# A change to a kernel

A Trainium2 kernel in Tile. Each change is traced through the code before it is run; then its result is given, and at the end why.

## The inputs

From the reference program:

~~~python
D_MODEL = 1024
BATCH = 1
SEQ = 1024
DEPTH = 1
N_HEADS = 8
N_KV_HEADS = 2
HEAD_DIM = 64
ATTN_WIDTH = N_HEADS * HEAD_DIM
KV_WIDTH = N_KV_HEADS * HEAD_DIM
WINDOW = 128
ATTN_BLOCK = 128
CONV_CH = 512
CONV_WIDTH = 31
Q_END = ATTN_WIDTH
K_END = Q_END + KV_WIDTH
V_END = K_END + KV_WIDTH
CONV_END = V_END + 2 * CONV_CH
IN_WIDTH = CONV_END + 2 * D_MODEL
N_EXPERTS = 32
TOP_K = 4
D_EXPERT = D_MODEL
SWIGLU_ALPHA = 1.702
SWIGLU_LIMIT = 7.0
MOE_BLOCK = 128
LN_EPS = 1e-5
DEEPNORM_ALPHA = (2 * DEPTH) ** 0.25
DEEPNORM_BETA = (8 * DEPTH) ** -0.25
kernel_name = "hybrid_swa_sink_conformer_moe_deepnorm"
_drawn_inputs = setup_inputs
def setup_inputs(seed: int = 0) -> dict:
    key = jax.random.key(seed)
    ks = jax.random.split(key, 24)
    def nrm(k, shape, scale):
        return jax.random.normal(k, shape, jnp.float32) * scale
    x = nrm(ks[0], (BATCH, SEQ, D_MODEL), 1.0)
    col_scale = jnp.ones((IN_WIDTH,), jnp.float32).at[K_END:V_END].set(DEEPNORM_BETA)
    w_in = nrm(ks[1], (DEPTH, D_MODEL, IN_WIDTH), D_MODEL ** -0.5) * col_scale
    b_in = nrm(ks[2], (DEPTH, IN_WIDTH), 0.02)
    attn_sinks = nrm(ks[3], (DEPTH, N_HEADS), 0.5)
    w_attn_br = nrm(ks[4], (DEPTH, ATTN_WIDTH, D_MODEL), ATTN_WIDTH ** -0.5 * DEEPNORM_BETA)
    conv_w = nrm(ks[5], (DEPTH, CONV_WIDTH, CONV_CH), CONV_WIDTH ** -0.5)
    conv_b = nrm(ks[6], (DEPTH, CONV_CH), 0.02)
    conv_ln_g = 1.0 + nrm(ks[7], (DEPTH, CONV_CH), 0.02)
    conv_ln_b = nrm(ks[8], (DEPTH, CONV_CH), 0.02)
    w_conv_br = nrm(ks[9], (DEPTH, CONV_CH, D_MODEL), CONV_CH ** -0.5 * DEEPNORM_BETA)
    b_conv_br = nrm(ks[10], (DEPTH, D_MODEL), 0.02)
    w_o = nrm(ks[11], (DEPTH, D_MODEL, D_MODEL), D_MODEL ** -0.5 * DEEPNORM_BETA)
    ln1_g = 1.0 + nrm(ks[12], (DEPTH, D_MODEL), 0.02)
    ln1_b = nrm(ks[13], (DEPTH, D_MODEL), 0.02)
    w_router = nrm(ks[14], (DEPTH, D_MODEL, N_EXPERTS), D_MODEL ** -0.5)
    b_router = nrm(ks[15], (DEPTH, N_EXPERTS), 0.01)
    w_up = nrm(ks[16], (DEPTH, N_EXPERTS, D_MODEL, 2 * D_EXPERT), D_MODEL ** -0.5)
    b_up = nrm(ks[17], (DEPTH, N_EXPERTS, 2 * D_EXPERT), 0.02)
    w_down = nrm(ks[18], (DEPTH, N_EXPERTS, D_EXPERT, D_MODEL), D_EXPERT ** -0.5 * DEEPNORM_BETA)
    b_down = nrm(ks[19], (DEPTH, N_EXPERTS, D_MODEL), 0.02)
    ln2_g = 1.0 + nrm(ks[20], (DEPTH, D_MODEL), 0.02)
    ln2_b = nrm(ks[21], (DEPTH, D_MODEL), 0.02)
    return {"x": x, "w_in": w_in, "b_in": b_in, "attn_sinks": attn_sinks, "w_attn_br": w_attn_br,
            "conv_w": conv_w, "conv_b": conv_b, "conv_ln_g": conv_ln_g, "conv_ln_b": conv_ln_b,
            "w_conv_br": w_conv_br, "b_conv_br": b_conv_br, "w_o": w_o, "ln1_g": ln1_g, "ln1_b": ln1_b,
            "w_router": w_router, "b_router": b_router, "w_up": w_up, "b_up": b_up,
            "w_down": w_down, "b_down": b_down, "ln2_g": ln2_g, "ln2_b": ln2_b}
def setup_inputs(seed=0):
    import zlib
    import numpy as np
    out = dict(_drawn_inputs(seed))
    spreads = {}
    factors = {'b_in': 5.049,
     'attn_sinks': 8.0,
     'conv_b': 5.464,
     'conv_ln_g': 7.29,
     'conv_ln_b': 8.0,
     'b_conv_br': 3.73,
     'b_router': 4.316,
     'b_up': 8.0,
     'b_down': 6.532,
     'ln2_g': 2.951,
     'ln2_b': 2.749}
    for name, (base, spread) in spreads.items():
        noise = np.random.default_rng([zlib.crc32(name.encode()), seed]).standard_normal(out[name].shape)
        drawn = base * np.exp(spread * noise) if base else spread * noise
        out[name] = jnp.asarray(drawn.astype(out[name].dtype))
    for name, factor in factors.items():
        out[name] = (out[name] * factor).astype(out[name].dtype)
    return out
~~~

## The kernel

This version passes the check below. Parts that the changes do not touch are left out, as marked.

~~~python
import math
from contextlib import ExitStack
import concourse.bass as bass
import concourse.tile as tile
from concourse import mybir
from concourse.masks import make_identity
from concourse._compat import with_exitstack
F32 = mybir.dt.float32
F32R = mybir.dt.float32r
BF16 = mybir.dt.bfloat16
I32 = mybir.dt.int32
U32 = mybir.dt.uint32
# ... lines 13 to 17 left out
P = 128
S = 1024
D = 1024
NB = 8
KC = 8
NE = 32
TOPK = 4
# ... lines 25 to 30 left out
LIM = 7.0
SWA = 1.702
SIGC = float(1.0 / (1.0 + math.exp(-SWA * LIM)))
NPX = 64
NSL = 24
COLS = 6
LNK = 0
SPL = (1, 0)
FIRST = 3
NORD = 7
MID = 16
T_AT, RT, LOG, SEL = (18, 22), 2, 6, 9
TQ = 9
TA, TB, TC, TD, TE = 0, 2, 3, 7, 2
# ... lines 45 to 54 stand in the diff
                              conv_w, conv_b, conv_ln_g, conv_ln_b, w_conv_br, b_conv_br, w_o, ln1_g,
                              ln1_b, w_router, b_router, w_up, b_up, w_down, b_down, ln2_g, ln2_b, out):
    nc = tc.nc
    x, w_in, b_in = x[0], w_in[0], b_in
    w_attn_br, w_conv_br, w_o = w_attn_br[0], w_conv_br[0], w_o[0]
    conv_w, w_router = conv_w[0], w_router[0]
    w_up, b_up, w_down, b_down = w_up[0], b_up[0], w_down[0], b_down[0]
    out = out[0]
    const = ctx.enter_context(tc.tile_pool(name="const", bufs=1))
    dram = ctx.enter_context(tc.tile_pool(name="dram", bufs=1, space=DRAM))
    ident = const.tile([P, P], F32, name="ident")
    make_identity(nc, ident)
    eps_t = const.tile([P, 1], F32, name="eps_t")
    nc.vector.memset(eps_t, EPS)
    hd = dram.tile([S + P, D], F32, name="hd")
    yd = dram.tile([S + P, D], F32, name="yd")
    bud = {w: dram.tile([NE, 2 * D], F32, name=f"bud{w}") for w in (P, 32)}
    xti = dram.tile([P, 2], I32, name="xti")
    tab = dram.tile([NE * TR, 2], F32, name="tab")
    def split(hi, lo, src):
        nc.scalar.activation(hi, src, AF.Copy)
        nc.vector.tensor_tensor(lo, src, hi.bitcast(F32), op=ALU.subtract)
    def mm3(o, ah, al, bh, bl, start, stop):
        nc.tensor.matmul(o, ah, bh, start=start, stop=False)
        nc.tensor.matmul(o, ah, bl, start=False, stop=False)
        nc.tensor.matmul(o, al, bh, start=False, stop=stop)
    def acc(name):
        return ps.tile([P, 512], F32, name=name, tag="acc", bufs=5)
# ... lines 83 to 101 stand in the diff
            self.aT = {}
            self.ys = {}
            self.brow = {}
        def t(self, tag, name, shape, dt=F32, bufs=2):
            return mo.tile(list(shape), dt, name=f"{self.pfx}{name}", tag=tag, bufs=bufs)
        def fetch(self, row=None):
# ... lines 108 to 120 stand in the diff
            w = self.blocks[i][0]
            xg = self.xg[i] = self.t("xg", f"xg{i}", [P, D], bufs=XG)
            nc.gpsimd.indirect_dma_start(out=xg[:w, :], out_offset=None, in_=hd[:, :],
# ... lines 124 to 134 stand in the diff
                    nc.tensor.transpose(t[:, k * w:(k + 1) * w], self.xg[i][:w, (k0 + k) * P:(k0 + k + 1) * P],
                                        ident[:w, :w])
                tv = t[:, :n * w].rearrange("p (k t) -> p k t", k=n)
                if len(self.x[i]) == 2:
                    split(self.x[i][0][:, k0:k0 + n, :], self.x[i][1][:, k0:k0 + n, :], tv)
                else:
                    nc.scalar.activation(self.x[i][0][:, k0:k0 + n, :], tv, AF.Copy)
        def load(self, s):
            ev = self.ev()
            self.raw[s], self.held[s] = [], []
            for h in range(2):
                raw = self.wslot(s, f"w{s}{h}")
                if s < 8:
                    v, k = s // 4, 2 * (s % 4) + h
                    src = w_up[bass.ds(ev, 1), k * P:(k + 1) * P, v * S:(v + 1) * S]
                else:
                    src = w_down[bass.ds(ev, 1), (s - 8) * 256:(s - 7) * 256, :].rearrange(
                        "e (p j) n -> p (e j) n", j=2)[:, h, :]
                nc.sync.dma_start(raw, src)
                self.raw[s].append(raw)
        def wslot(self, s, name, dt=F32):
            early = [j for j in wfree if (j in wraw) == (name[0] == "w")]
            i = early[0] if early else wfree[0]
            wfree.remove(i)
            wraw.discard(i)
            self.held[s].append(i)
            return mo.tile([P, D], dt, name=f"{self.pfx}{name}", tag=f"W{i}", bufs=1)
        def split_w(self, s, h):
            if self.split:
                hi = self.wslot(s, f"h{s}{h}", F32R)
                lo = self.wslot(s, f"l{s}{h}", F32R)
                split(hi, lo, self.raw[s][h])
                if not self.keep:
                    wraw.add(self.held[s][0])
                    wfree.append(self.held[s].pop(0))
# ... lines 170 to 181 stand in the diff
                        "e (g n) -> e g n", g=ng)
                    for g in range(ng):
                        nc.gpsimd.dma_start(bg[g * w:(g + 1) * w], src[:, g].to_broadcast([w, 8 * w]))
        def bias_of(self, u):
            if u in self.brow:
# ... lines 187 to 215 stand in the diff
                            for g in range(ng):
                                if s < 8 and w == 32:
                                    rhs = b.rearrange("p (a f b t) -> p a b f t", a=2, b=2, t=2)[:, g // 2, g % 2]
                                else:
                                    rhs = b[:, g * 8 * w:(g + 1) * 8 * w]
                                nc.tensor.matmul(self.acc[i][0][g * w:(g + 1) * w, :8 * w], a[:, k, :], rhs,
# ... lines 222 to 280 stand in the diff
        wctx = ExitStack()
        wp = wctx.enter_context(tc.tile_pool(name="wp", bufs=2))
        ps = dctx.enter_context(tc.tile_pool(name="ps", bufs=1, space=PSUM))
        dctx.enter_context(tc.manual_schedule())
        def slot(tag, name, dt=F32, shape=(P, S)):
            return dn.tile(list(shape), dt, name=name, tag=tag)
        def mmps(name):
            return ps.tile([P, 512], F32, name=name, tag="mm", bufs=3)
        def tmp(name, shape=(P, S)):
            return wp.tile(list(shape), F32, name=name, tag="tmp", bufs=4)
        XH = [slot(f"X{k}", f"xh{k}", F32R) for k in range(KC)]
        XL = [slot(f"X{8 + k}", f"xl{k}", F32R) for k in range(KC)]
        halves = [slice(0, 512), slice(512, 1024)]
        class Unit:
            def __init__(self, name, srcs, nk, y, post):
                self.name, self.srcs, self.nk, self.y, self.post_of = name, srcs, nk, y, post
            def load(self):
                self.raw = wp.tile([P, self.nk, P], F32, name="wraw" + self.name, tag="wraw", bufs=2)
                for dst, src in self.srcs:
                    nc.sync.dma_start(self.raw[dst], src)
            def split(self):
                self.wh = wp.tile([P, self.nk, P], F32R, name="wh" + self.name, tag="wh")
                self.wl = wp.tile([P, self.nk, P], F32R, name="wl" + self.name, tag="wl")
                split(self.wh, self.wl, self.raw)
# ... lines 305 to 315 left out
        def in_cols(*cols):
            n = P // len(cols)
            return [((slice(None), slice(None), slice(i * n, (i + 1) * n)),
                     w_in[:, c0:c0 + n].rearrange("(k p) n -> p k n", p=P)) for i, c0 in enumerate(cols)]
        U = []
        xin = []
        def load_x(b):
            t = slot(f"O{b}", f"xin{b}")
            nc.sync.dma_start(t, x[b * P:(b + 1) * P, :])
            xin.append(t)
        QM = dn.tile([P, KC, S], F32, name="qkv", tag="QM")
# ... lines 327 to 341 left out
        def post_q(c):
            def post(h, sl, t):
                nc.scalar.activation(Q[c][:, sl], t, AF.Identity, bias=bq[:, c:c + 1])
            return post
        def post_k(h, sl, t):
            nc.scalar.activation(KT[:, sl], t, AF.Identity, bias=bin_c(4))
        vf = []
        def post_v(h, sl, t):
            if h == 0:
                vf.append(tmp("v"))
            nc.scalar.activation(vf[0][:, sl], t, AF.Identity, bias=bin_c(5))
        A, SG = [], {}
        def post_ug(c):
            def post(h, sl, t):
                if h == 0:
                    SG[c] = tmp(f"sg{c}")
                nc.scalar.activation(SG[c][:, sl], t, AF.Sigmoid, bias=bin_c(10 + c))
# ... lines 359 to 364 left out
        GT, M, GB = {}, [], {}
        def post_ga(c):
            def post(h, sl, t):
                if h == 0:
                    GT[c] = tmp(f"gt{c}")
                nc.scalar.activation(GT[c][:, sl], t, AF.Sigmoid, bias=bin_c(14 + c))
            return post
        def post_ya(c):
            def post(h, sl, t):
                if not M:
                    M.append(dn.tile([P, KC, S], F32, name="merged", tag="QM"))
                nc.vector.tensor_tensor(M[0][:, c, sl], t, GT[c][:, sl], op=ALU.mult)
            return post
        def post_gb(c):
            def post(h, sl, t):
                if h == 0:
                    GB[c] = slot(f"O{c}", f"gb{c}")
                nc.scalar.activation(GB[c][:, sl], t, AF.Sigmoid, bias=bin_c(22 + c))
# ... lines 383 to 390 left out
        cols = lambda c: slice(c * P, (c + 1) * P)
        U.append(Unit("uk", in_cols(Q_END), KC, X, post_k))
        U.append(Unit("uvv", in_cols(K_END), KC, X, post_v))
        for c in range(4):
            U.append(Unit(f"ug{c}", in_cols(V_END + 512 + c * P), KC, X, post_ug(c)))
            U.append(Unit(f"uv{c}", in_cols(V_END + c * P), KC, X, post_uv(c)))
            if c == 0:
                for q in range(4):
                    U.append(Unit(f"uq{q}", in_cols(q * 64, (q + 4) * 64), KC, X, post_q(q)))
        ga = [Unit(f"ga{c}", in_cols(C_END + c * P), KC, X, post_ga(c)) for c in range(KC)]
        for c in range(KC):
            ya = Unit(f"ya{c}", [(slice(g * 64, (g + 1) * 64), w_attn_br[g * 256:(g + 1) * 256, cols(c)]
# ... lines 403 to 405 left out
        for c in range(KC):
            U.append(Unit(f"gb{c}", in_cols(C_END + D + c * P), KC, X, post_gb(c)))
        for c in range(KC):
            U.append(Unit(f"yb{c}", [(slice(None), w_conv_br[:, cols(c)].rearrange("(c p) n -> p c n", p=P))], 4,
                          lambda: (ZH, ZL), post_yb(c)))
        def ahead(i):
            if i + 2 < len(U):
                U[i + 2].load()
            if i + 1 < len(U):
                U[i + 1].split()
# ... lines 416 to 438 left out
        for c in range(4):
            a = slot(f"A{c}", f"a{c}", shape=(P, PAD + S))
            nc.gpsimd.memset(a[:, :PAD], 0.0)
            A.append(a)
# ... lines 443 to 450 left out
        for t in (hd, yd):
# ... lines 452 to 460 left out
        nc.vector.tensor_copy(swap[:, 0:64], ident[:, 64:128])
        nc.vector.tensor_copy(swap[:, 64:128], ident[:, 0:64])
        def columns():
            t = ps.tile([P, 512], F32, name="pcol_ps", tag="o", bufs=1)
            nc.tensor.transpose(t[:, :50], prow, ident[:50, :50])
            nc.vector.tensor_copy(pcol, t[:, :50])
            t = ps.tile([P, 512], F32, name="cw_ps", tag="pt", bufs=2)
            for c in range(4):
                nc.tensor.transpose(t[:, c * CW:(c + 1) * CW], cwr[:, c * P:(c + 1) * P], ident[:CW, :CW])
# ... lines 470 to 478 left out
        for q in range(2):
            qs = slice(q * 256, (q + 1) * 256)
            ts = [ps.tile([P, 2, 256], F32, name=f"xT0{q}{j}", tag=tag, bufs=n)
                  for j, (tag, n) in enumerate(banks[4 * q:4 * q + 4])]
            for i in range(2):
                for k in range(KC):
                    nc.tensor.transpose(ts[k // 2][:, k % 2, i * P:(i + 1) * P], xin[2 * q + i][:, k * P:(k + 1) * P],
                                        ident)
            for j in range(4):
                for k in (2 * j, 2 * j + 1):
                    nc.scalar.activation(XH[k][:, qs], ts[j][:, k % 2, :], AF.Copy)
# ... lines 490 to 492 left out
                if q == SPL[0] and j == SPL[1]:
                    U[0].split()
        U[0].mm(0, {COLS: columns})
        for k in range(KC):
            t = ps.tile([P, 512], F32, name=f"xT1{k}", tag=("s", "pt")[k % 2], bufs=2)
            for i in range(4):
                nc.tensor.transpose(t[:, i * P:(i + 1) * P], xin[4 + i][:, k * P:(k + 1) * P], ident)
            split(XH[k][:, halves[1]], XL[k][:, halves[1]], t)
# ... lines 501 to 507 left out
        def conv_taps():
            for c in range(4):
                C.append(slot(f"C{c}", f"c{c}"))
# ... lines 511 to 530 left out
        def keys(b):
            k0 = max(b - 1, 0) * P
            return k0, (b + 1) * P - k0
        def scores(b, cs=(0, 2)):
            k0, W = keys(b)
# ... lines 536 to 542 left out
            for c0 in cs:
                t = [ps.tile([P, 2, 256], F32, name=f"s{b}{c0}{g}", tag="s", bufs=2) for g in range(2)]
                for c in range(2):
                    for g in range(2):
                        gs = slice(g * 64, (g + 1) * 64)
                        nc.tensor.matmul(t[g][:, c, :W], Q[c0 + c][gs, b * P:(b + 1) * P], KT[gs, k0:k0 + W],
# ... lines 549 to 553 left out
        def softmax(b):
            k0, W = keys(b)
            mx, nm, es, dsum = [wp.tile([P, 8], F32, name=f"{n}{b}", tag=n) for n in ("mx", "nm", "es", "dsum")]
            for j in range(2):
                nc.vector.tensor_reduce(mx[:, 4 * j:4 * j + 4], SC[b][j][:, :, :W], axis=AX.X, op=ALU.max)
# ... lines 559 to 563 left out
            for j in range(8):
                nc.scalar.activation(sc[j][:, :W], sc[j][:, :W], AF.Exp, bias=nm[:, j:j + 1],
                                     accum_out=dsum[:, j:j + 1])
            DS[b] = es, dsum
        def normalise(b):
            k0, W = keys(b)
# ... lines 570 to 574 left out
        class Values:
            def __init__(self, b):
                self.b = b
                self.k0, W = keys(b)
                self.nk = W // P
                self.ot = ps.tile([P, 512], F32, name=f"o{b}", tag="o", bufs=1)
                self.js = [(kc, g) for kc in range(self.nk) for g in range(2)]
            def pT(self, j):
                if j < len(self.js):
                    kc, g = self.js[j]
                    pt = ps.tile([P, 512], F32, name=f"pt{self.b}{kc}{g}", tag="pt", bufs=2)
                    for c in range(4):
                        nc.tensor.transpose(pt[:, c * P:(c + 1) * P], SC[self.b][2 * c + g][:, kc * P:(kc + 1) * P],
                                            ident)
                    nc.scalar.activation(PT[j], pt, AF.Copy)
            def pv(self, j):
                for kc, g in self.js[j:j + 2]:
                    nc.tensor.matmul(self.ot[g * 64:(g + 1) * 64, :], VT[:, self.k0 // P + kc, g * 64:(g + 1) * 64],
                                     PT[j + g], start=kc == 0, stop=kc == self.nk - 1)
            def hooks(self):
                steps = (lambda: self.pT(0), lambda: self.pT(1), lambda: self.pT(2),
                         lambda: (self.pT(3), self.pv(0)), lambda: self.pv(2))
                return dict(zip(V_AT, steps))
            def split(self):
                for c in range(4):
                    nc.scalar.activation(OH[c][:, cols(self.b)], self.ot[:, cols(c)], AF.Copy)
# ... lines 601 to 606 left out
        for h in range(2):
            t = ps.tile([P, 512], F32, name=f"vT{h}", tag="pt", bufs=2)
            for i in range(4):
                nc.tensor.transpose(t[:, i * P:(i + 1) * P], vf[0][:, (4 * h + i) * P:(4 * h + i + 1) * P], ident)
            nc.scalar.activation(VT[:, 4 * h:4 * h + 4, :], t.rearrange("p (b d) -> p b d", b=4), AF.Copy)
        for b in range(NB + 1):
# ... lines 613 to 620 left out
            U[i].mm(1, dict(zip(S_AT, (lambda: scores(b + 1, (0,)), lambda: scores(b + 1, (2,)))))
# ... lines 622 to 625 left out
            if b:
                v.split()
# ... lines 628 to 632 left out
        wide = {}
        def ln_sums():
            taps(4 * CW)
            sm = wide["s"] = tmp("csum")
# ... lines 637 to 640 left out
        def parts(n):
            wide[n, "h"], wide[n, "l"] = slot("O6", f"{n}h", F32R), slot("O7", f"{n}l", F32R)
            src = wide[n] if n == "s" else wide["q", 0]
            split(wide[n, "h"], wide[n, "l"], src)
        def ln_total(n, key, name):
            for h, sl in enumerate(halves):
                t = ps.tile([P, 512], F32, name=f"{name}{h}", tag="s", bufs=2)
                nc.tensor.matmul(t, onesr, wide[n, "h"][:, sl], start=True, stop=False)
                nc.tensor.matmul(t, onesr, wide[n, "l"][:, sl], start=False, stop=True)
                wide[key, h] = t
        def ln_center():
            for h, sl in enumerate(halves):
                for c in range(4):
                    nc.vector.tensor_tensor(C[c][:, sl], C[c][:, sl], wide["m", h], op=ALU.subtract)
        def ln_squares():
            for c in range(4):
                sq = wide["q", c] = tmp(f"sq{c}")
                nc.scalar.activation(sq, C[c], AF.Square)
        def ln_sumsq():
            sm = wide["q", 0]
            for c in range(1, 4):
                nc.vector.tensor_tensor(sm, sm, wide["q", c], op=ALU.add)
            parts("v")
        def ln_rstd():
            rs = wide["r"] = tmp("rs")
            for h, sl in enumerate(halves):
                nc.scalar.activation(rs[:, sl], wide["v", h], AF.Sqrt, bias=eps_t)
# ... lines 668 to 670 left out
        def swish(c):
            g_, b_ = pcol[:, 34 + c:35 + c], pcol[:, 38 + c:39 + c]
            sg = tmp(f"zs{c}")
            nc.scalar.activation(sg, C[c], AF.Sigmoid, bias=b_, scale=g_)
            z = tmp(f"z{c}")
            nc.vector.tensor_scalar(z, C[c], g_, b_, op0=ALU.mult, op1=ALU.add)
            nc.vector.tensor_tensor(z, z, sg, op=ALU.mult)
            zh, zl = slot(f"A{c}", f"zh{c}", F32R), slot(f"C{c}", f"zl{c}", F32R)
            split(zh, zl, z)
            ZH.append(zh)
            ZL.append(zl)
# ... lines 682 to 688 left out
        def load_wo(k):
            wraws[k] = wp.tile([P, D], F32, name=f"wo{k}", tag="tmp", bufs=4)
# ... lines 691 to 695 left out
        def split_wo(k):
            wh, wl = slot(f"X{k}", f"woh{k}", F32R), slot(f"X{8 + k}", f"wol{k}", F32R)
            split(wh, wl, wraws.pop(k))
            WH.append(wh)
            WL.append(wl)
# ... lines 701 to 711 left out
        for c in range(KC):
            i = 38 + c
            ahead(i)
            if c + 2 < KC:
# ... lines 716 to 725 left out
        M = M[0]
        wctx.close()
        wp = dctx.enter_context(tc.tile_pool(name="wp2", bufs=2, reuse_waits="tile"))
        rt = ctx.enter_context(tc.tile_pool(name="rt", bufs=1, side="right", reuse_waits="tile"))
        LG = []
        for i, ap in enumerate((ln1_g, ln1_b)):
            row = slot(f"C{i}", f"lrow{i}", shape=(1, D))
# ... lines 733 to 735 left out
            LG.append(bc)
# ... lines 737 to 744 left out
        for g in range(4):
            nc.gpsimd.memset(g32[g * 32:(g + 1) * 32], float(g))
            nc.gpsimd.memset(g64[g * 32:(g + 1) * 32], float(g // 2))
        before = rt.tile([P, P], BF16, name="before")
        nc.gpsimd.memset(before, 1.0)
        nc.gpsimd.affine_select(before, before, pattern=[[1, P]], compare_op=ALU.is_gt, fill=0.0, base=0,
                                channel_multiplier=-1)
        onesb = rt.tile([P, P], BF16, name="onesb")
        nc.gpsimd.memset(onesb, 1.0)
        IDX = (rt.tile([P, NE, 4, 2], F32, name="slt"), rt.tile([P, NE, 4], I32, name="gi"),
               rt.tile([P, NE, 4], I32, name="si"))
        REC = wp.tile([P, NB, TOPK, 2], F32, name="rec", tag="rec", bufs=1)
        for b in range(NB):
            nc.gpsimd.tensor_scalar(REC[:, b, :, 0], prt.to_broadcast([P, TOPK]), float(b * P), None, op0=ALU.add)
        ids = rt.tile([1, NE], I32, name="ids")
# ... lines 760 to 768 stand in the diff
            nc.gpsimd.tensor_tensor(id4, id4, ident[:, g * NE:(g + 1) * NE], op=ALU.add)
        ida = wp.tile([P, P], F32, name="ida", tag="ida", bufs=1)
        nc.gpsimd.tensor_scalar(ida, ident, ALPHA, None, op0=ALU.mult)
        wr = slot("C2", "wr", shape=(P, KC, NE))
        nc.sync.dma_start(wr, w_router.rearrange("(k p) e -> p k e", p=P))
        brow = wp.tile([1, NE], F32, name="brow0", tag="brow0", bufs=1)
        nc.sync.dma_start(brow, b_router)
        brt = slot("A2", "brt", shape=(P, NE))
        nc.gpsimd.partition_broadcast(brt, brow)
        bdr, bd = slot("O4", "bdr"), slot("O7", "bd", F32R)
        for g in range(3):
            nc.sync.dma_start(bdr[g * NE:(g + 1) * NE, :], b_down)
        MSK = slot("A3", "MSK", BF16, (P, NB, NE))
        CM = wp.tile([P, NB + 1, NE], BF16, name="CM", tag="CM", bufs=1)
        RGT = slot("C3", "RGT", F32R, (P, NB, P))
        MS, ST, RG, WO, YB, DST = {}, {}, {}, {}, {}, {}
        def wo_split(b):
            MS[b] = tuple(wp.tile([P, KC, P], F32R, name=f"m{a}{b}", tag=f"w{a}") for a in "hl")
            split(MS[b][0], MS[b][1], M[:, :, b * P:(b + 1) * P])
        def wo_mm(b, h, mid={}):
# ... lines 789 to 791 left out
            for ml, W in ((MS[b][0], WH), (MS[b][0], WL), (MS[b][1], WH)):
                for k in range(KC):
                    nc.tensor.matmul(t, ml[:, k, :], W[k][:, sl], start=n == 0, stop=n == 3 * KC - 1)
# ... lines 795 to 804 left out
        def ln1(b, mid=None):
# ... lines 806 to 809 left out
            nc.scalar.activation(rstd, mv[:, 1:2], AF.Sqrt, bias=eps_t)
# ... lines 811 to 820 left out
        def route_T(b, is_=range(2)):
            if 0 in is_:
                HT[b] = slot(f"O{2 + b % 2}", f"hT{b}", shape=(P, KC, P))
            hT = HT[b]
            for i in is_:
                t = ps.tile([P, 512], F32, name=f"hTp{b}{i}", tag="s", bufs=2)
                for k in range(4):
                    nc.tensor.transpose(t[:, k * P:(k + 1) * P], HB[b][:, (4 * i + k) * P:(4 * i + k + 1) * P], ident)
                nc.scalar.activation(hT[:, 4 * i:4 * i + 4, :], t.rearrange("p (k t) -> p k t", k=4), AF.Copy)
        def route(b):
            hT = HT.pop(b)
            t = ps.tile([P, 512], F32, name=f"lgp{b}", tag="o", bufs=1)
            for k in range(KC):
                g = slice(k % 4 * NE, (k % 4 + 1) * NE)
# ... lines 835 to 838 left out
        def select(b):
# ... lines 840 to 844 left out
            ng, ex, es = sm(b, "ng", [1]), sm(b, "ex", [TOPK]), sm(b, "esum", [1])
            nc.vector.max(top, lgt)
            nc.vector.tensor_scalar(ng, top[:, 0:1], -1.0, None, op0=ALU.mult)
            nc.scalar.activation(ex, top[:, :TOPK], AF.Exp, bias=ng, accum_out=es)
# ... lines 849 to 853 left out
            nc.vector.tensor_reduce(mk, e4.rearrange("p k e -> p e k"), axis=AX.X, op=ALU.add)
# ... lines 855 to 860 left out
        def rank(b):
# ... lines 862 to 868 left out
            e4r, rk, dst = sm(b, "e4r", [TOPK, NE]), sm(b, "rk", [TOPK]), sm(b, "dst", [TOPK], I32)
            nc.vector.tensor_tensor(e4r, e4, t[:, None, :NE].to_broadcast([P, TOPK, NE]), op=ALU.mult)
            nc.vector.tensor_reduce(rk, e4r, axis=AX.X, op=ALU.add)
            nc.vector.scalar_tensor_tensor(dst, tif, float(TR), rk, op0=ALU.mult, op1=ALU.add)
            RG[b], DST[b] = e4, dst
        def place(b):
            for k in range(TOPK):
                nc.gpsimd.indirect_dma_start(out=tab[:, :], out_offset=bass.IndirectOffsetOnAxis(
                    ap=DST[b][:, k:k + 1], axis=0), in_=REC[:, b, k, :], in_offset=None)
        def weigh(b):
# ... lines 879 to 882 left out
            nc.vector.tensor_reduce(gt, e4g.rearrange("p k e -> p e k"), axis=AX.X, op=ALU.add)
            eng = nc.gpsimd if b < NB - 2 else nc.vector
            eng.tensor_copy(rg[:, 0:2, :], gt[:, None, :].to_broadcast([P, 2, NE]))
            eng.tensor_tensor(rg[:, 2, :], gt, rg[:, 0, :].bitcast(F32), op=ALU.subtract)
            RG[b] = rg
        def ranks_T(b):
            n = 3 * NE
            t = ps.tile([P, 512], F32, name=f"rgp{b}", tag="o", bufs=1)
            nc.tensor.transpose(t[:n, :P], RG[b].rearrange("p g e -> p (g e)").bitcast(F32), ident)
            nc.scalar.activation(RGT[:n, b, :], t[:n, :P], AF.Copy)
# ... lines 893 to 895 left out
        def y_init(b):
            yi = slot("O3" if b == NB - 1 else f"O{4 + b % 2}", f"yi{b}")
            for h, sl in enumerate(halves):
                nc.vector.scalar_tensor_tensor(yi[:, sl], HB[b][:, sl], ALPHA, YB[b, h], op0=ALU.mult, op1=ALU.add)
            (nc.sync if b < NB - 3 else nc.scalar).dma_start(yd[b * P:(b + 1) * P, :], yi)
        def y_ps(b, tag):
            for h, sl in enumerate(halves):
# ... lines 903 to 905 left out
        def y_out(b):
            yi = slot(f"O{4 + b % 2}", f"yi{b}")
            for h, sl in enumerate(halves):
                nc.scalar.activation(yi[:, sl], YB[b, h], AF.Copy)
            nc.scalar.dma_start(yd[b * P:(b + 1) * P, :], yi)
# ... lines 911 to 917 left out
        def order():
            t = OR["t"]
            krow, kcol, cmp = small("krow", [NE, NE]), small("kcol", [NE, 1]), small("cmp", [NE, NE])
            nc.vector.scalar_tensor_tensor(krow, t[:NE, 0:NE], float(NE), rev[:NE], op0=ALU.mult, op1=ALU.add)
            nc.vector.scalar_tensor_tensor(kcol, t[:NE, NE:NE + 1], float(NE), rcol, op0=ALU.mult, op1=ALU.add)
            nc.vector.tensor_scalar(cmp, krow, kcol, None, op0=ALU.is_gt)
            erank = OR["rank"] = small("erank", [NE, 1])
            nc.vector.tensor_reduce(erank, cmp, axis=AX.X, op=ALU.add)
        def order_onehot():
            nc.vector.tensor_scalar(o2, iota0[:NE], OR["rank"], None, op0=ALU.is_equal)
        rcol = small("rcol", [NE, 1])
        nc.gpsimd.tensor_scalar(rcol, prt[:NE], -1.0, float(NE - 1), op0=ALU.mult, op1=ALU.add)
        bcol = small("bcol", [NE, 2, P])
        nc.gpsimd.tensor_copy(bcol[:, 1, :], prt[:NE].to_broadcast([NE, P]))
        gated = [0]
        def expert_of(j):
            ev = {}
            def value(eng=None):
                key = gated[0], eng
                if key not in ev:
# ... lines 938 to 944 stand in the diff
        for b in range(NB):
            last = b == NB - 1
            if 1 <= b < NB - 2:
                wo_load(b + 2)
            wo_mm(b, 0, dict(zip(T_AT, (lambda: route_T(b - 1, (0,)), lambda: route_T(b - 1, (1,))))) if b else {})
            wo_post(b, 0)
            if b == 1:
                nc.scalar.activation(bd[:3 * NE], bdr[:3 * NE], AF.Copy)
                nc.gpsimd.tensor_tensor(bd[NE:2 * NE], bdr[NE:2 * NE], bd[NE:2 * NE].bitcast(F32), op=ALU.subtract)
            if not last:
                wo_split(b + 1)
            sel = {RT: lambda: ranks_T(b - 2) if b > 1 else None, LOG: lambda: route(b - 1), SEL: lambda: select(b - 1)} if b else {}
            if not last:
# ... lines 958 to 982 left out
        nc.scalar.activation(ids, t[0:1, 64:64 + NE], AF.Copy)
# ... lines 984 to 1007 left out
    wfree, wraw = list(range(NSL)), set()
    with tc.manual_schedule():
# ... lines 1010 to 1013 left out
        pos = {(e.pfx, s): g for g, (e, s) in enumerate(G)}
        nloaded = 0
        nsplit = 0
        def fits(g):
# ... lines 1018 to 1020 left out
            for t in range(g + 1, total):
                while t >= 0 and q < min(2 * t + AHEAD, 2 * total):
# ... lines 1023 to 1025 left out
                    if e.split:
# ... lines 1027 to 1029 left out
                        free += not e.keep
                    q += 1
                if t >= 0:
                    e = G[t][0]
                    free += (6 if e.keep else 4) if e.split else 2
# ... lines 1035 to 1046 left out
        def overflow():
# ... lines 1048 to 1051 left out
            nc.vector.tensor_tensor(over, t[:, 0:NE], capr, op=ALU.subtract)
# ... lines 1053 to 1055 left out
            for m in range(1, S // P):
                nc.vector.scalar_tensor_tensor(nx, over, float(m * P), nx, op0=ALU.is_gt, op1=ALU.add)
# ... lines 1058 to 1065 left out
            nc.vector.tensor_reduce(xcol[:, 1:2], cum2, axis=AX.X, op=ALU.add)
            nc.vector.tensor_tensor(cum, cum, nx, op=ALU.subtract)
            nc.vector.scalar_tensor_tensor(cum, cum, -float(P), capr, op0=ALU.mult, op1=ALU.add)
            nc.vector.tensor_scalar(nx, iota0, xcol[:, 1:2], None, op0=ALU.is_equal)
            nc.vector.tensor_tensor(idr, idr, nx, op=ALU.mult)
            nc.vector.tensor_reduce(xcol[:, 0:1], idr, axis=AX.X, op=ALU.add)
            nc.vector.tensor_tensor(cum, cum, nx, op=ALU.mult)
            nc.vector.tensor_reduce(xcol[:, 2:3], cum, axis=AX.X, op=ALU.add)
            nc.vector.scalar_tensor_tensor(xcol[:, 2:3], prt, float(P), xcol[:, 2:3], op0=ALU.mult, op1=ALU.add)
            nc.vector.scalar_tensor_tensor(xcol[:, 1:2], xcol[:, 0:1], float(TR), xcol[:, 2:3], op0=ALU.mult, op1=ALU.add)
            nc.vector.tensor_scalar(xcol[:, 1:2], xcol[:, 1:2], float(NE * TR - P), None, op0=ALU.min)
# ... lines 1077 to 1082 left out
        def at(g, f, *a):
            todo.setdefault(g, []).append((f, a))
        blocks = [(e, i) for e in ex for i in range(e.nb)]
        g0 = {e.pfx: pos[e.pfx, 0] for e in ex}
        tpos = [g0[e.pfx] - 2 - e.nb + i for e, i in blocks]
        for n, e in enumerate(ex):
            p = g0[e.pfx] - 4 * (n % 2)
# ... lines 1090 to 1092 left out
            for v in range(2):
                q = pos[e.pfx, 4 * v]
# ... lines 1095 to 1100 left out
            for i in range(e.nb):
                at(pos[e.pfx, 4 + i], e.act_T, 0, i)
                at(pos[e.pfx, 8 + (i > 0)], e.act_T, 1, i)
                at(pos[e.pfx, 11], e.scale_out, i)
            at(pos[e.pfx, 11] + 2, e.scatter)
        for n, (e, i) in enumerate(blocks):
            if n >= XG:
                f = g0[e.pfx] // 24 * 24
                at(max(tpos[n - XG], f - 12), e.gather, i)
        for n, (e, i) in enumerate(blocks):
            if e is not ex[0]:
                at(tpos[n], e.x_T, i)
        def behind(g):
            for f, a in sorted(todo.pop(g, ()), key=lambda fa: rank_of.index(fa[0].__name__)):
# ... lines 1115 to 1118 left out
        for e, i in blocks[:XG]:
# ... lines 1120 to 1127 left out
        for g in sorted(g for g in todo if g < 0):
            behind(g)
        nc.vector.tensor_copy(bcol[:, 0, :], ccol[0:NE].to_broadcast([NE, P]))
        for g, (e, s) in enumerate(G):
            split_ahead(g)
            e.mm(s, (lambda i: e.x_T(i) if i else None) if g == 0 else None)
            if g == 200:
                overflow()
            load_ahead(g)
            behind(g)
        for g in sorted(todo):
            behind(g)
    nxv = nc.values_load(nxi[0:1, 0:1], min_val=0, max_val=NPX)
    with tc.For_i(0, nxv, 1) as it:
        xe = mo.tile([1, 2], I32, name="xe", tag="xe")
        nc.sync.dma_start(xe, xti[bass.ds(it, 1), :])
# ... lines 1144 to 1150 stand in the diff
        e.x_T(0)
        for s in range(12):
            e.load(s)
            e.mm(s)
            if s in (3, 7):
                for u in (s // 2 - 1, s // 2):
                    e.load_row(u)
                    e.bias_of(u)
                e.swiglus(s // 4)
                e.act_T(s // 4, 0)
        e.scale_out(0)
        e.scatter()
    mctx.close()
    fin = ctx.enter_context(tc.tile_pool(name="fin", bufs=2, reuse_waits="tile"))
    FY, LG2 = [], []
    for b in range(NB):
        FY.append(fin.tile([P, D], F32, name=f"fy{b}", tag="fy", bufs=8))
        nc.sync.dma_start(FY[b], yd[b * P:(b + 1) * P, :])
        if b < 2:
            row = fin.tile([1, D], F32, name=f"l2row{b}", tag=f"l2row{b}", bufs=1)
            nc.scalar.dma_start(row, (ln2_g, ln2_b)[b])
            bc = fin.tile([P, D], F32, name=f"l2bc{b}", tag=f"l2bc{b}", bufs=1)
            nc.gpsimd.partition_broadcast(bc, row)
            LG2.append(bc)
    for b in range(NB):
# ... lines 1176 to 1182 left out
        nc.scalar.activation(rstd, mv[:, 1:2], AF.Sqrt, bias=eps_t)
        nc.vector.reciprocal(rstd, rstd)
        for c in range(2) if b >= NB - 2 else (None,):
            cs = slice(None) if c is None else slice(c * 512, (c + 1) * 512)
# ... lines 1187 to 1189 left out
            else:
                nc.scalar.activation(y[:, cs], y[:, cs], AF.Copy, scale=rstd)
# ... lines 1192 to 1196 left out
_OUTS = [((1, S, D), 'float32')]
def kernel(**inputs):
# ... lines 1199 to 1205 left out
    for name in _INS:
        a = _np.ascontiguousarray(inputs[name])
        arrays[f"in_{name}_dram"] = a
        args.append(nc.dram_tensor(f"in_{name}_dram", a.shape, _mybir.dt.from_np(a.dtype), kind="ExternalInput").ap())
    for i, (shape, dtype) in enumerate(_OUTS):
        dt = _mybir.dt.from_np(_np.dtype(dtype))
        args.append(nc.dram_tensor(f"out_{i}_dram", shape, dt, kind="ExternalOutput").ap())
# ... lines 1213 to 1216 left out
~~~

## The check

Each version is built for the chip and then run in the instruction-level simulator with its race detector on. The run must end, and the outputs must be finite and agree with the reference within bounds. A version can fail by a data race, a semaphore race, a deadlock, NaN or inf, wrong values, a read of memory that it has not written, or a refusal by the build. The simulator fills memory that was never written with NaN and refuses most reads of bytes that still belong to an earlier tile. Tile gives a tile its slot at its first write; tiles of one tag take their slots in the order in which the code first writes them, while other ready work may be reordered; a deadlock over slots is found when the kernel is built.

## Change 1, to the kernel above

~~~diff
--- before.py
+++ after.py
@@ -45,10 +45,12 @@
 AHEAD = 6
 BROW, BC, ACTB, XG = 2, 3, 3, 3
 V_AT, S_AT = (2, 3, 4, 5, 7), (0, 3)
-CAPS = [320, 288, 256, 256, 256, 256, 192, 192, 192, 160, 160, 160, 160, 128, 128, 128,
-        128, 128, 128, 96, 96, 96, 96, 96, 96, 64, 64, 64, 64, 64, 64, 64]
-PAIRS = [(6, 31), (1, 30), (13, 19), (2, 29), (9, 14), (7, 20), (21, 22), (0, 28), (15, 23), (3, 27), (10, 16), (8, 24),
-         (11, 17), (4, 26), (12, 18), (5, 25)]
+WIDTHS = [(128, 128, 64), (128, 128, 32), (124, 124), (120, 120), (116, 116), (112, 112), (120, 64), (120, 64), (112, 64),
+          (128, 32), (120, 32), (120, 32), (112, 32), (120,), (112,), (112,), (112,), (112,), (112,), (96,), (88,), (80,),
+          (76,), (72,), (64,), (64,), (64,), (64,), (64,), (64,), (64,), (64,)]
+CAPS = [sum(ws) for ws in WIDTHS]
+PAIRS = [(6, 31), (1, 30), (13, 19), (2, 29), (9, 14), (3, 28), (20, 21), (0, 27), (15, 22), (4, 26), (10, 16), (8, 23),
+         (11, 17), (7, 24), (12, 18), (5, 25)]
 TR = 9 * P
 @with_exitstack
 def kernel_body(ctx: ExitStack, tc: tile.TileContext, x, w_in, b_in, attn_sinks, w_attn_br,
@@ -83,19 +85,19 @@
     def trp(name):
         return ps.tile([P, 512], F32, name=name, tag="tr", bufs=3)
     class Expert:
-        def __init__(self, pfx, cap, ev, idx, fast=True):
-            self.pfx, self.cap, self.ev = pfx, cap, ev
+        def __init__(self, pfx, widths, ev, idx, fast=True):
+            self.pfx, self.ev = pfx, ev
             self.m, self.gi, self.si = idx
-            full, rest = divmod(cap, P)
-            self.blocks = [(P, i * P) for i in range(full)]
-            c = full * P
-            for w in (64, 32):
-                if rest & w:
-                    self.blocks.append((w, c))
-                    c += w
+            self.blocks, c = [], 0
+            for w in widths:
+                self.blocks.append((w, c))
+                c += w
             self.nb = len(self.blocks)
-            self.split = fast and full > 0
-            self.keep = any(w < P for w, c in self.blocks)
+            self.ng = [P // w if w in (32, 64) else 1 for w in widths]
+            self.np = [w * g for w, g in zip(widths, self.ng)]
+            self.wide = [g == 1 for g in self.ng]
+            self.split = fast and any(self.wide)
+            self.keep = not all(self.wide)
             self.raw, self.held, self.hi, self.lo, self.bias = {}, {}, {}, {}, {}
             self.xg, self.x = {}, {}
             self.act = {}
@@ -108,13 +110,12 @@
             if row is None:
                 row = self.ev(nc.gpsimd) * TR
             for i, (w, c) in enumerate(self.blocks):
-                for g in range(P // w):
+                for g in range(self.ng[i]):
                     nc.gpsimd.dma_start(self.m[g * w:(g + 1) * w, i, :], tab[bass.ds(row + c, w), :])
         def indices(self):
-            r = slice(0, self.nb)
-            nc.vector.tensor_copy(self.gi[:, r], self.m[:, r, 0])
             for i, (w, c) in enumerate(self.blocks):
-                if w < P:
+                nc.vector.tensor_copy(self.gi[:w, i:i + 1], self.m[:w, i, 0:1])
+                if not self.wide[i]:
                     nc.vector.tensor_scalar(self.si[:, i:i + 1], self.m[:, i, 0:1], float(P // w),
                                             (g32 if w == 32 else g64), op0=ALU.mult, op1=ALU.add)
         def gather(self, i):
@@ -124,11 +125,12 @@
                                          in_offset=bass.IndirectOffsetOnAxis(ap=self.gi[:w, i:i + 1], axis=0))
         def x_T(self, i):
             w = self.blocks[i][0]
-            if w == P and self.split:
-                self.x[i] = tuple(self.t(f"x{a}{w}", f"x{a}{i}", [P, KC, w], F32R) for a in "hl")
+            tw = P if self.wide[i] else w
+            if self.wide[i] and self.split:
+                self.x[i] = tuple(self.t(f"x{a}{tw}", f"x{a}{i}", [P, KC, w], F32R) for a in "hl")
             else:
-                self.x[i] = (self.t(f"xh{w}", f"xr{i}", [P, KC, w]),)
-            n = 4 if w == P else 8
+                self.x[i] = (self.t(f"xh{tw}", f"xr{i}", [P, KC, w]),)
+            n = 4 if self.wide[i] else 8
             for k0 in range(0, KC, n):
                 t = trp(f"{self.pfx}xt{i}{k0}")
                 for k in range(n):
@@ -170,12 +172,12 @@
                 self.hi.setdefault(s, []).append(hi)
                 self.lo.setdefault(s, []).append(lo)
         def load_row(self, u):
-            if any(w == P for w, c in self.blocks):
+            if any(self.wide):
                 row = self.brow[u] = self.t("brow", f"br{u}", [1, 512], bufs=BROW)
                 nc.gpsimd.dma_start(row, bud[P][bass.ds(self.ev(nc.gpsimd), 1), u * 512:(u + 1) * 512])
         def load_bias(self, v):
             for i, (w, c) in enumerate(self.blocks):
-                if w < P:
+                if not self.wide[i]:
                     ng = P // w
                     bg = self.bias[v, i] = self.t(f"bg{w}", f"bg{i}{v}", [P, 8 * w])
                     src = bud[P if w == 64 else 32][bass.ds(self.ev(nc.gpsimd), 1), v * S:(v + 1) * S].rearrange(
@@ -187,29 +189,29 @@
                 bc = self.t("bc", f"bc{u}", [P, 512], bufs=BC)
                 nc.gpsimd.partition_broadcast(bc, self.brow.pop(u))
                 for i, (w, c) in enumerate(self.blocks):
-                    if w == P:
+                    if self.wide[i]:
                         self.bias[u // 2, i, u % 2] = bc
         def mm(self, s, before=None):
             if s < 8 and s % 4 == 0 or s == 8:
-                self.acc = [[acc(f"{self.pfx}{'d' if s == 8 else 'u'}{s}{i}{h}") for h in range(2 if w == P else 1)]
+                self.acc = [[acc(f"{self.pfx}{'d' if s == 8 else 'u'}{s}{i}{h}") for h in range(1 + self.wide[i])]
                             for i, (w, c) in enumerate(self.blocks)]
             raw, hi, lo = self.raw.pop(s), self.hi.pop(s, None), self.lo.pop(s, None)
             for i, (w, c) in enumerate(self.blocks):
                 if before:
                     before(i)
                 lhs = self.x[i] if s < 8 else self.aT[i]
-                ng = P // w
+                ng = self.ng[i]
                 for kk in range(2):
                     k = 2 * (s % 4) + kk if s < 8 else 2 * (s - 8) + kk
                     st, sp = k == 0, k == KC - 1
-                    if w == P and self.split:
+                    if self.wide[i] and self.split:
                         terms = [(lhs[0], hi[kk]), (lhs[0], lo[kk]), (lhs[1], hi[kk])]
                     else:
                         terms = [(lhs[0], raw[kk])]
-                    if w == P:
+                    if self.wide[i]:
                         for h in range(2):
                             for j, (a, b) in enumerate(terms):
-                                nc.tensor.matmul(self.acc[i][h], a[:, k, :], b[:, h * 512:(h + 1) * 512],
+                                nc.tensor.matmul(self.acc[i][h][:w], a[:, k, :], b[:, h * 512:(h + 1) * 512],
                                                  start=st and j == 0, stop=sp and j == len(terms) - 1)
                     else:
                         for j, (a, b) in enumerate(terms):
@@ -222,59 +224,68 @@
                                                  start=st and j == 0, stop=sp and j == len(terms) - 1)
             wfree.extend(self.held.pop(s))
         def swiglu(self, v, i, h=0):
-            w = self.blocks[i][0]
-            n = min(512, 8 * w)
+            w, np = self.blocks[i][0], self.np[i]
+            n = 512 if self.wide[i] else 8 * w
             if h == 0:
-                self.act[v, i] = self.t(f"act{w}", f"act{i}{v}", [P, 4 * w], bufs=ACTB if w == P else 2)
-            tt = self.t("t", f"t{v}{i}{h}", [P, n])
-            nc.vector.tensor_tensor(tt, self.acc[i][h][:, :n], self.bias[(v, i, h) if w == P else (v, i)], op=ALU.add)
-            sg = self.t("sg", f"sg{v}{i}{h}", [P, n // 2])
+                self.act[v, i] = (self.t("act128", f"act{i}{v}", [P, 512], bufs=ACTB) if self.wide[i] else
+                                  self.t(f"act{w}", f"act{i}{v}", [P, 4 * w]))
+            tt = self.t("t", f"t{v}{i}{h}", [P, n])[:np]
+            b = self.bias[(v, i, h) if self.wide[i] else (v, i)]
+            nc.vector.tensor_tensor(tt, self.acc[i][h][:np, :n], b[:np], op=ALU.add)
+            sg = self.t("sg", f"sg{v}{i}{h}", [P, n // 2])[:np]
             nc.scalar.activation(sg, tt[:, 0::2], AF.Sigmoid, scale=SWA)
             ln = tt[:, 1::2]
             nc.vector.tensor_scalar(ln, ln, 1.0 - LIM, 1.0 + LIM, op0=ALU.max, op1=ALU.min)
             nc.vector.scalar_tensor_tensor(ln, tt[:, 0::2], LIM, ln, op0=ALU.min, op1=ALU.mult)
-            nc.vector.scalar_tensor_tensor(self.act[v, i][:, h * 256:h * 256 + n // 2], sg, SIGC, ln, op0=ALU.min,
+            nc.vector.scalar_tensor_tensor(self.act[v, i][:np, h * 256:h * 256 + n // 2], sg, SIGC, ln, op0=ALU.min,
                                            op1=ALU.mult)
         def swiglus(self, v):
-            for i, (w, c) in enumerate(self.blocks):
-                for h in range(2 if w == P else 1):
+            for i in range(self.nb):
+                for h in range(1 + self.wide[i]):
                     self.swiglu(v, i, h)
         def act_T(self, v, i):
             w = self.blocks[i][0]
+            tw = P if self.wide[i] else w
             if v == 0:
-                if w == P and self.split:
-                    self.aT[i] = tuple(self.t(f"a{a}{w}", f"a{a}{i}", [P, KC, w], F32R) for a in "hl")
+                if self.wide[i] and self.split:
+                    self.aT[i] = tuple(self.t(f"a{a}{tw}", f"a{a}{i}", [P, KC, w], F32R) for a in "hl")
                 else:
-                    self.aT[i] = (self.t(f"ah{w}", f"ar{i}", [P, KC, w]),)
+                    self.aT[i] = (self.t(f"ah{tw}", f"ar{i}", [P, KC, w]),)
             t = trp(f"{self.pfx}aT{i}{v}")
-            nq = w // 32
             k0 = 4 * v
-            av = self.act[v, i].rearrange("p (g f j) -> p g j f", f=P, j=min(w // 32, 2))
-            for q in range(nq):
-                nc.tensor.transpose(t[:, q * P:(q + 1) * P], av[:, q // 2, q % 2, :] if w == P else av[:, 0, q, :],
-                                    ident)
-            if w == 64:
-                tv = t[:, :2 * P].rearrange("p (j g t) -> p g j t", j=2, g=2)
-                dst = [a[:, k0:k0 + 4, :].rearrange("p (g j) t -> p g j t", g=2) for a in self.aT[i]]
+            dst = [a[:, k0:k0 + 4, :] for a in self.aT[i]]
+            if self.wide[i]:
+                av = self.act[v, i].rearrange("p (g f j) -> p g j f", f=P, j=2)
+                for q in range(4):
+                    nc.tensor.transpose(t[:, q * w:(q + 1) * w], av[:w, q // 2, q % 2, :], ident[:w, :w])
+                tv = t[:, :4 * w].rearrange("p (k t) -> p k t", t=w)
             else:
-                tv = t[:, :nq * P].rearrange("p (k t) -> p k t", t=w)
-                dst = [a[:, k0:k0 + 4, :] for a in self.aT[i]]
+                nq = w // 32
+                av = self.act[v, i].rearrange("p (f j) -> p j f", j=nq)
+                for q in range(nq):
+                    nc.tensor.transpose(t[:, q * P:(q + 1) * P], av[:, q, :], ident)
+                if w == 64:
+                    tv = t[:, :2 * P].rearrange("p (j g t) -> p j g t", j=2, g=2)
+                    dst = [a.rearrange("p (g j) t -> p j g t", g=2) for a in dst]
+                else:
+                    tv = t[:, :P].rearrange("p (k t) -> p k t", t=w)
             if len(dst) == 2:
                 split(dst[0], dst[1], tv)
             else:
                 nc.scalar.activation(dst[0], tv, AF.Copy)
         def scale_out(self, i):
-            w = self.blocks[i][0]
-            n = D * w // P
-            ys = self.ys[i] = self.t(f"ys{w}", f"ys{i}", [P, n])
+            w, np = self.blocks[i][0], self.np[i]
+            n = D // self.ng[i]
+            ys = self.t("ys128" if self.wide[i] else f"ys{w}", f"ys{i}", [P, n])
+            self.ys[i] = ys[:np]
             for h, a in enumerate(self.acc[i]):
                 m = min(n, 512)
-                nc.scalar.activation(ys[:, h * m:(h + 1) * m], a[:, :m], AF.Copy, scale=self.m[:, i, 1:2])
+                nc.scalar.activation(ys[:np, h * m:(h + 1) * m], a[:np, :m], AF.Copy, scale=self.m[:np, i, 1:2])
         def scatter(self):
-            for i, (w, c) in enumerate(self.blocks):
-                nc.gpsimd.indirect_dma_start(out=yd.rearrange("t (c d) -> (t c) d", c=P // w),
+            for i, np in enumerate(self.np):
+                nc.gpsimd.indirect_dma_start(out=yd.rearrange("t (c d) -> (t c) d", c=self.ng[i]),
                                              out_offset=bass.IndirectOffsetOnAxis(
-                                                 ap=(self.gi if w == P else self.si)[:, i:i + 1], axis=0),
+                                                 ap=(self.gi if self.wide[i] else self.si)[:np, i:i + 1], axis=0),
                                              in_=self.ys.pop(i), in_offset=None, compute_op=ALU.add)
     with ExitStack() as dctx:
         dn = dctx.enter_context(tc.tile_pool(name="dn", bufs=1))
@@ -760,9 +771,8 @@
         ids2 = rt.tile([1, NE], I32, name="ids2")
         nxi = rt.tile([1, 1], I32, name="nxi")
         capr = rt.tile([P, NE], F32, name="capr")
-        for c in sorted(set(CAPS)):
-            i, n = CAPS.index(c), CAPS.count(c)
-            nc.gpsimd.memset(capr[:, i:i + n], float(c))
+        for i, c in enumerate(CAPS):
+            nc.gpsimd.memset(capr[:, i:i + 1], float(c))
         id4 = wp.tile([P, NE], F32, name="id4", tag="id4", bufs=1)
         nc.gpsimd.tensor_copy(id4, ident[:, 0:NE])
         for g in range(1, P // NE):
@@ -938,7 +948,7 @@
                     src = (ids, ids2)[gated[0]]
                     ev[key] = (eng or nc.sync).value_load(src[0:1, j:j + 1], min_val=0, max_val=NE - 1)
                 return ev[key]
-            return Expert(f"p{j}", CAPS[j], value, [t[:, j] for t in IDX])
+            return Expert(f"p{j}", WIDTHS[j], value, [t[:, j] for t in IDX])
         ex = [expert_of(j) for pair in PAIRS for j in pair]
         wo_load(2)
         wo_split(0)
@@ -1144,7 +1154,7 @@
         ev = {n: n.value_load(xe[0:1, 0:1], min_val=0, max_val=NE - 1) for n in (nc.sync, nc.gpsimd)}
         row = nc.gpsimd.value_load(xe[0:1, 1:2], min_val=0, max_val=NE * TR - P)
         idx = [mo.tile([P, 4, 2], F32, name="xm", tag="xm"), mo.tile([P, 4], I32, name="xgi", tag="xgi"), None]
-        e = Expert("x", P, lambda eng=nc.sync: ev[eng], idx, fast=False)
+        e = Expert("x", (P,), lambda eng=nc.sync: ev[eng], idx, fast=False)
         e.fetch(row)
         e.indices()
         e.gather(0)
~~~

### Trace

1. The hunks in diff order.
 - `WIDTHS` replaces `CAPS` as the source of block widths; `CAPS` becomes their sums, and `PAIRS` is reordered.
 - `Expert.__init__` takes widths and adds `ng`, `np` and `wide`; `cap` goes.
 - `fetch` and `indices` use `ng[i]` and rows `[:w]`.
 - `x_T` names tags by `tw` and shapes tiles `[P, KC, w]`.
 - `load_row`, `load_bias`, `bias_of` and `mm` test `wide`, and the accumulator output becomes `[:w]`.
 - `swiglu`, `act_T`, `scale_out` and `scatter` work on `[:np]` or `[:w]` rows.
 - `capr` is filled column by column, and `Expert("x", (P,), ...)` matches the new signature.

2. Tables. The `WIDTHS` lines hold 9, 13 and 10 entries, so 32. Are the sums descending, as ranks 0 to 31 want? They are 320, 288, 248, 240, 232, 224, 184, 184, 176, 160, 152, 152, 144, 120, five of 112, 96, 88, 80, 76, 72, eight of 64: 4308 in all. The routing makes 1024 × 4 = 4096 entries, and an expert above its capacity goes to the overflow loop. `PAIRS` in order of its numbers gives each of 0 to 31 once: 6, 31, 1, 30, 13, 19, 2, 29, 9, 14, 3, 28, 20, 21, 0, 27, 15, 22, 4, 26, 10, 16, 8, 23, 11, 17, 7, 24, 12, 18, 5, 25. Nothing is dropped or done twice.

3. Overflow with capacities that are no multiple of 32. The start row is `id*TR + (P*slot + cap)`; the printed lines take any `capr`, with `cum * -P + capr` and `prt * P`. An extra block begins below rank 1024 and reads 128 rows, so ends below 1152 = `TR`. The sums stay under 36864, exact in fp32. The 32 `memset`s fill columns 0 to 31, the same bytes as the grouped ones did. Lines 1048 to 1065 are left out in part, and `overflow` itself is not in the diff.

4. `fetch` and `indices`. Could a row be read that `fetch` did not write? For w = 124, `ng` is 1, rows 0 to 123 are loaded, and `gi[:124]` is copied from `m[:124, i, 0:1]`. The old whole-column copy would have read rows 124 to 127 unwritten; the new one does not. For w = 64, two copies fill rows 0 to 127, for w = 32 four; `si` reads all 128 rows of `m`, only under `not self.wide[i]`. `gi[:w]` suffices for the narrow gather, which takes `gi[:w, i:i + 1]`. The index tile has 4 columns and the longest expert 3 blocks. Closed by the slices agreeing.

5. `x_T`. With w = 124, the transposes take `xg[:124, 128 columns]` and `ident[:124,:124]` and write `t[:, k*124:(k+1)*124]`; n = 4 fills 496 columns, inside one bank of 512. The read is `t[:, :496]`, exactly what was written. w = 76 gives 304. Narrow blocks use n = 8: 8 × 64 = 512, 8 × 32 = 256. The destination `[P, KC, w]` is written in full by k0 = 0 and 4, low and high parts alike. The tag `xh128` now sees tiles of 120, 128, 124 and so on; a tag's slots are sized to its largest tile, so the first-written 120 does not limit the 128. No SBUF growth, since 128 is still the maximum.

6. `mm`. Output `acc[i][h][:w]`, stationary `a[:, k, :]` of 128 × w, moving 512 columns: w ≤ 128 columns, one bank. The first term has `start` at k = 0, j = 0, and `stop` on k = 7, last j. Can the rounding of the zero region up to quadrants hurt? For w = 76 it touches partitions 0 to 95 of that bank, as the Trainium skill's PSUM page says; the bank belongs to one accumulator alone, and rows 76 to 95 are never read. Does each wide block get two accumulators? `range(1 + self.wide[i])` is 2 for True and 1 for False. The most is 5, for (128,128,64) and (128,128,32), equal to `bufs=5`.

7. `swiglu`. `tt`, `sg`, bias and accumulator are all cut to `np`. For w = 120: `np` 120, n 512, bias `bc[:120]`, act columns 0 to 255 then 256 to 511. For w = 64: `np` 128, n 512, act `[P, 256]`. For w = 32: n 256, act `[P, 128]`. The bias key is `(v, i, h)` for wide, set by `bias_of` under the same test, and `(v, i)` for narrow. One PSUM input per vector instruction, and all operands begin at partition 0. `ACTB` and the default 2 match the old buffer counts.

8. `act_T`. Wide: `act` `[P,512]` seen as g = 2, f = 128, j = 2; `av[:w, q//2, q%2, :]` is w × 128, its transpose fills `t[:, q*w:(q+1)*w]` for q = 0 to 3, and `tv = t[:, :4*w]` goes to a `[P, 4, w]` destination. The rows of `act` above w, unwritten, are not read. Narrow w = 64: nq 2, f = 128, same view as the old one with g = 1; the destination rearrange is moved and, like `tv`, now ordered `p j g t`, so the copy is the same.

9. `scale_out` and `scatter`. n = 1024, 512 or 256 by `ng` 1, 2, 4. `ys[:np]` is written in full and only those rows scatter, with `gi[:np]` (written to w = `np`) or `si[:128]`. `yd` is viewed with c = 1, 2 or 4, as `P // w` gave. For c = 1 a w of 124 would have given 128 // 124 = 1 in any case. Repeated indices could come only from filler rows of `tab`; the lines that fill it are left out, and the change does not touch them.

10. Slot order and deadlock. Wide blocks per pair: experts 0 to 5 have two and are paired with 27, 30, 29, 28, 26, 25, all (64,); every other pair has at most one each, so two for the two slots of `xh128`, `ah128`, `ys128`. Narrow 64s: pairs (6,31), (0,27), (7,24) hold two, and `xh64` has two. At most one 32 per pair. Can the next pair need `xh128` early? The pair's 24 steps put the second expert 4 after the first (`4 * (n % 2)`), and its `x_T` at g0 − 2 − nb + i comes after the earlier pair's s = 7. Experts 19 to 23 now become split and use more `W` slots; `fits` counts from `e.split` and `e.keep`, which are still set. A pair of two split experts, (9, 14), existed before. The first three blocks, (120, 64) and (64), keep the shape of the initial gathers.

11. `keep` and `split`. For (112,): split True, keep False, so raw slots are returned after the split and `mm` uses `hi` and `lo`. For (120, 64): keep True, raw is used by the narrow block. For (64,): split False, raw only. For "x": `fast=False`, `wide` True, raw fp32 operands on both sides. All consistent. Lines 1095 to 1100, which queue `swiglu` work, are left out; whether they test a width cannot be seen, though the printed `swiglus` goes by `wide`.

12. Weighing. No printed line gives a fault. The riskiest new access is the partial-row block: `gi`, `m`, `act` and the accumulators above row w are unwritten. It is closed by `[:w]` in `indices` and `gather`, by `[:np]` in `swiglu`, `scale_out` and `scatter`, and by `av[:w, ...]` with `ident[:w, :w]` in `act_T`. The remaining risk is slot pressure or an unseen width test. The forecast is that it passes.

Verdict before the run: it passes the check (chance of passing: 80 in 100).

### Result

The version passed the check. It also gave the right result on a Trainium2 chip.

## Why change 1 passed

A near version read memory that it had not written, or went out of bounds:

~~~text
RuntimeError: Attempt to read data for sbuf tensor slt_3627 (id: 337) accessed memory that's potentially conflicting with
  - wo4_3339 (line 702, id: 293)
~~~

From that version to this one:

~~~diff
--- before.py
+++ after.py
@@ -114,7 +114,6 @@
                     nc.gpsimd.dma_start(self.m[g * w:(g + 1) * w, i, :], tab[bass.ds(row + c, w), :])
         def indices(self):
-            r = slice(0, self.nb)
-            nc.vector.tensor_copy(self.gi[:, r], self.m[:, r, 0])
             for i, (w, c) in enumerate(self.blocks):
+                nc.vector.tensor_copy(self.gi[:w, i:i + 1], self.m[:w, i, 0:1])
                 if not self.wide[i]:
                     nc.vector.tensor_scalar(self.si[:, i:i + 1], self.m[:, i, 0:1], float(P // w),
~~~

The easiest place to break is the index conversion, because `WIDTHS` brings in blocks such as 124 and 120 that fill neither a whole column nor, repeated, 128 rows.
`self.ng` is 1 for them, so `fetch` loads only `self.m[0:w, i, :]`: 120 rows for the first block of expert 6, leaving rows 120 to 127 of that column unwritten.

The near version kept `nc.vector.tensor_copy(self.gi[:, r], self.m[:, r, 0])`, which reads all 128 rows of every used column.
Its message names `slt`, the tile behind `self.m`, and bytes still held by `wo4`. That fits a read of rows `fetch` never wrote; which expert tripped it is likely `p6`, the first of `PAIRS`, since the message does not say.
The two versions differ only in this copy, so it is the cause.

The passing line is `nc.vector.tensor_copy(self.gi[:w, i:i + 1], self.m[:w, i, 0:1])`: each column is read no further than `fetch` wrote it, and the gather takes `self.gi[:w, i:i + 1]`.
The remaining full-height read, `self.m[:, i, 0:1]`, stands under `not self.wide[i]`, where two copies of 64 or four of 32 fill 128 rows.

The rule, that most reads of bytes that still belong to an earlier tile are refused, comes from the message and the check.

The trace in hindsight. Step 4 decided it: it named the old whole-column copy, rows 124 to 127 left unwritten for w = 124, and the sliced copy that closes it; the near run bears it out.

One statement is false. Step 10: "keep the shape of the initial gathers". The blocks of experts 6 and 31 were 128, 64 and 64 wide and are now 120, 64 and 64, so the first gather fills 120 rows.

Recounted and sound: 32 entries, sum 4308, five accumulators at most, experts 19 to 23 newly split.

Step 10's timing of `x_T` against the earlier pair, and its view of `fits`, rested on left-out lines, as did the `swiglu` queueing in step 11. The pass shows no deadlock in those, and the chip run gave the right result.

To carry over. When block widths stop filling the 128 partitions, compare each full-height read of an index or scale tile with the rows its loading DMAs now write, and follow the helper rows per block width.
